# A change to a kernel

A Trainium2 kernel in Tile. Each change is traced through the code before it is run; then its result is given, and at the end why.

## The inputs

From the reference program:

~~~python
D_MODEL = 1024
BATCH = 1
SEQ = 2048
DEPTH = 1
N_META = 16
BLOCK = 128
PAD = BLOCK - N_META
HEAD_DIM = 64
SB_HEADS = 8
SB_WIDTH = SB_HEADS * HEAD_DIM
SWA_Q_HEADS = 16
SWA_KV_HEADS = 2
SWA_GROUP = SWA_Q_HEADS // SWA_KV_HEADS
SWA_WIDTH = SWA_Q_HEADS * HEAD_DIM
SWA_KV_WIDTH = SWA_KV_HEADS * HEAD_DIM
WINDOW = 128
ROPE_THETA = 10000.0
RMS_EPS = 1e-6
SPLITS = (SB_WIDTH, SB_WIDTH, SB_WIDTH, SWA_WIDTH, SWA_KV_WIDTH, SWA_KV_WIDTH, SB_WIDTH, SWA_WIDTH, D_MODEL, D_MODEL)
IN_COLS = sum(SPLITS)
kernel_name = "hybrid_stickbreak_swa_sink_gated"
_drawn_inputs = setup_inputs
def setup_inputs(seed: int = 0) -> dict:
    key = jax.random.key(seed)
    ks = jax.random.split(key, 10)
    f32 = jnp.float32
    x = jax.random.normal(ks[0], (BATCH, SEQ, D_MODEL), f32)
    meta_tokens = jax.random.normal(ks[1], (N_META, D_MODEL), f32)
    norm_gain = 1.0 + 0.02 * jax.random.normal(ks[2], (DEPTH, D_MODEL), f32)
    w_in = jax.random.normal(ks[3], (DEPTH, D_MODEL, IN_COLS), f32) * D_MODEL ** -0.5
    w_branch_sb = jax.random.normal(ks[4], (DEPTH, SB_WIDTH, D_MODEL), f32) * SB_WIDTH ** -0.5
    w_branch_swa = jax.random.normal(ks[5], (DEPTH, SWA_WIDTH, D_MODEL), f32) * SWA_WIDTH ** -0.5
    w_out = jax.random.normal(ks[6], (DEPTH, D_MODEL, D_MODEL), f32) * D_MODEL ** -0.5
    attn_sinks = jax.random.normal(ks[7], (DEPTH, SWA_Q_HEADS), f32)
    final_norm_gain = 1.0 + 0.02 * jax.random.normal(ks[8], (D_MODEL,), f32)
    return {"x": x, "meta_tokens": meta_tokens, "norm_gain": norm_gain, "w_in": w_in,
            "w_branch_sb": w_branch_sb, "w_branch_swa": w_branch_swa, "w_out": w_out,
            "attn_sinks": attn_sinks, "final_norm_gain": final_norm_gain}
def setup_inputs(seed=0):
    import zlib
    import numpy as np
    out = dict(_drawn_inputs(seed))
    spreads = {}
    factors = {'meta_tokens': 4.942, 'norm_gain': 8.0, 'attn_sinks': 8.0, 'final_norm_gain': 3.0}
    for name, (base, spread) in spreads.items():
        noise = np.random.default_rng([zlib.crc32(name.encode()), seed]).standard_normal(out[name].shape)
        drawn = base * np.exp(spread * noise) if base else spread * noise
        out[name] = __import__('jax').numpy.asarray(drawn.astype(out[name].dtype))
    for name, factor in factors.items():
        out[name] = (out[name] * factor).astype(out[name].dtype)
    return out
~~~

## The kernel

This version passes the check below.

~~~python
from contextlib import ExitStack
import concourse.bass as bass
import concourse.tile as tile
from concourse import mybir
from concourse._compat import with_exitstack
F32 = mybir.dt.float32
F32R = mybir.dt.float32r
I32 = mybir.dt.int32
AF = mybir.ActivationFunctionType
ALU = mybir.AluOpType
AX = mybir.AxisListType
PSUM = bass.MemoryType.PSUM
DRAM = bass.MemoryType.DRAM
P = 128
D = 1024
KT = D // P
SEQ = 2048
NM = 16
GT = 512
RW = GT + NM
NB = SEQ // P
EPS = 1e-6
LT = 5
XS = 4
QB = 4
MID = 3
XP = (3, 7)
HS = True
SR = 1.05
ULAG = 3
AB = 6
QW = 6.0
C_SBQ, C_SBK, C_SBV, C_SWQ, C_SWK, C_SWV, C_SBZ, C_SWZ, C_GSB, C_GSW = (
    0, 512, 1024, 1536, 2560, 2688, 2816, 3328, 4352, 5376)
def f32(ap):
    return ap.bitcast(F32)
@with_exitstack
def tile_kernel(ctx, tc, x, xt, meta, metat, gain, w_in, w_sb, w_sw, w_out, sinks, fgain,
                cost, sint, ident_c, sel_c, out):
    nc = tc.nc
    V, A, G, T = nc.vector, nc.scalar, nc.gpsimd, nc.tensor
    def DMA(dst, src):
        nc.sync.dma_start(*(t.bitcast(F32) if t.dtype == F32R else t for t in (dst, src)))
    ctx.enter_context(tc.manual_schedule(engines={mybir.EngineType.PE}))
    cp = ctx.enter_context(tc.tile_pool(name="const", bufs=1, side="left"))
    dp = ctx.enter_context(tc.tile_pool(name="dram", bufs=1, space=DRAM))
    pp = ctx.enter_context(tc.tile_pool(name="ps", bufs=1, space=PSUM))
    def ps(tag):
        return pp.tile([P, 512], F32, tag=tag, name="ps_" + tag, bufs={"g": 2, "z": 2, "zm": 1, "t": 2, "o": 1}[tag])
    A.preload_act_table_set("natural_log_exp_and_others")
    ident = cp.tile([P, P], F32, name="ident")
    DMA(ident, ident_c)
    gn = cp.tile([P, KT], F32, name="gn")
    DMA(gn, gain.rearrange("o (k p) -> p (o k)", p=P))
    sel = cp.tile([P, 2, P], I32, name="sel")
    skb = cp.tile([P, 16], F32, name="skb")
    def late_consts():
        for i in range(2):
            DMA(sel[:, i, :], sel_c)
        DMA(skb, sinks.to_broadcast([P, 16]))
    vm = cp.tile([P, 4, 2, P], F32R, name="vm")
    wm = [cp.tile([P, GT], F32R, name=f"wm{i}") for i in range(2)]
    vn = cp.tile([P, 4], F32, name="vn")
    vf = cp.tile([P, 16], F32, name="vf")
    mx = cp.tile([P, KT, 48], F32R, name="mx")
    for t in (vm, mx):
        V.memset(f32(t), 0.0)
    def dram(name, shape, dt=F32):
        return dp.tile(shape, dt, tag=name, name=name)
    qd = [[dram(f"qd{p}_{g}", [2, P, GT], F32R) for g in range(4)] for p in range(4)]
    kd = [[dram(f"kd{p}_{g}", [2, P, GT + (NM if g == 3 else 0)], F32R) for g in range(4)] for p in range(4)]
    vd = [[dram(f"vd{p}_{g}", [2, P, 4, P], F32R) for g in range(4)] for p in range(4)]
    zs = [[dram(f"zs{p}_{g}", [P, GT]) for g in range(4)] for p in range(4)]
    zw = [[dram(f"zw{p}_{g}", [P, GT]) for g in range(4)] for p in range(8)]
    gs = [[dram(f"gs{p}_{g}", [P, GT]) for g in range(4)] for p in range(8)]
    gw = [[dram(f"gw{p}_{g}", [P, GT]) for g in range(4)] for p in range(8)]
    od = [[dram(f"od{p}_{g}", [P, GT]) for g in range(4)] for p in range(4)]
    ow = [[dram(f"ow{p}_{g}", [P, GT]) for g in range(4)] for p in range(8)]
    ksv = dram("ksv", [P, 4, P], F32R)
    vsv = dram("vsv", [P, 2 * P], F32R)
    vsplit, hsplit = [False], [True]
    def split(h, l, src):
        if hsplit[0]:
            A.copy(h, src)
        else:
            G.tensor_scalar(h, src, 1.0, 1.0, op0=ALU.mult, op1=ALU.mult)
        (V if vsplit[0] else G).tensor_tensor(l, src, f32(h), op=ALU.subtract)
    def evac_split(h, l, acc, scale=1.0):
        A.activation(h, acc, AF.Copy, scale=scale)
        V.scalar_tensor_tensor(l, acc, scale, f32(h), op0=ALU.mult, op1=ALU.subtract)
    def rsqrt(r, ssq, pool):
        V.tensor_scalar(ssq, ssq, 1.0 / D, EPS, op0=ALU.mult, op1=ALU.add)
        A.activation(r, ssq, AF.Ln)
        A.activation(r, r, AF.Exp, scale=-0.5)
        t = pool.tile([P, 4], F32, tag="nwt", name="nwt", bufs=2)[:r.shape[0], :r.shape[1]]
        V.tensor_tensor(t, r, r, op=ALU.mult)
        V.tensor_tensor(t, t, ssq, op=ALU.mult)
        V.tensor_scalar(t, t, -0.5, 1.5, op0=ALU.mult, op1=ALU.add)
        V.tensor_tensor(r, r, t, op=ALU.mult)
    clock = [0.0]
    def weave(main, side, ratio, credit=0.0):
        for c in main:
            clock[0] += c
            credit = min(credit + c * ratio, 6.0)
            while credit > 0:
                n = next(side, None)
                if n is None:
                    credit = float("-inf")
                    break
                if n == 0:
                    credit = 0.0
                    break
                credit -= n
        return credit
    def chain(*gens):
        for g in gens:
            yield from g
    def drain(*gens):
        for _ in chain(*gens):
            pass
    wp = ctx.enter_context(tc.tile_pool(name="w", bufs=1, side="right"))
    kept = {}
    put_off, ready = [], {}
    def weights(c0, w=w_in):
        if c0 in ready:
            return ready.pop(c0)
        n = w.shape[2]
        wh, wl = (wp.tile([P, KT, P], F32R, tag=t, name=t, bufs=3)[:, :n, :] for t in ("wh", "wl"))
        key = w.name, c0
        if key in kept:
            for t, k in zip((wh, wl), kept.pop(key)):
                DMA(t, k)
            return wh, wl
        raw = wp.tile([P, KT, P], F32, tag="raw", name="raw", bufs=2)[:, :n, :]
        DMA(raw, w[c0 // P])
        split(wh, wl, raw)
        kept[key] = [dram(f"{t}_{w.name}_{c0}", [P, n, P], F32R) for t in "hl"]
        for t, k in zip((wh, wl), kept[key]):
            if put_off is None:
                DMA(k, t)
            else:
                put_off.append((k, t))
        return wh, wl
    cst = ExitStack()
    def rings():
        lp = cst.enter_context(tc.tile_pool(name="cl", bufs=1, side="left"))
        return lambda dt=F32R: lp.tile([P, GT], dt, tag="L", name="ringl", bufs=32)
    def gated(src, zz, k, g, ring, stg):
        a, b = stg(), stg()
        DMA(a, src[k][g])
        DMA(b, zz[k][g])
        V.tensor_tensor(a, a, b, op=ALU.mult)
        h, l = ring(), ring()
        A.copy(h, a)
        V.tensor_tensor(l, a, f32(h), op=ALU.subtract)
        return h, l
    def finish(ringl, osw, first):
        cp = cst.enter_context(tc.tile_pool(name="wb", bufs=1, side="right"))
        banks = iter(range(1 << 30))
        def bank():
            return ps("gzt"[next(banks) % 3])
        def ringr(dt=F32R):
            return cp.tile([P, GT], dt, tag="R", name="ringr", bufs=32)
        def small(tag, bufs):
            return cp.tile([P, GT], F32, tag=tag, name=tag, bufs=bufs)
        fg = cp.tile([P, D], F32, name="fg")
        DMA(fg, fgain.to_broadcast([P, D]))
        def project(acc, ws, ox):
            nk = len(ox)
            for k in range(nk):
                (wh, wl), (h, l) = ws, ox[k]
                T.matmul(acc, lhsT=wh[:, k, :], rhs=h, start=k == 0, stop=False)
                T.matmul(acc, lhsT=wh[:, k, :], rhs=l, start=False, stop=False)
                T.matmul(acc, lhsT=wl[:, k, :], rhs=h, start=False, stop=k == nk - 1)
        for half, groups in enumerate(halves):
            part, merged, wo = {}, {}, {}
            def out_weights(k, ch):
                raw = small("a", AB)
                DMA(raw, w_out[0, k * P:(k + 1) * P, ch * GT:(ch + 1) * GT])
                h, l = wo[k, ch] = ringr(), ringr()
                A.copy(h, raw)
                V.tensor_tensor(l, raw, f32(h), op=ALU.subtract)
            osw2 = {}
            ws_of = {}
            order = [(d, g) for ds in ([0, 1, 2], *([d] for d in range(3, 8))) for g in groups for d in ds]
            for d, g in order:
                if d == 4 and g == groups[0]:
                    osb = {(k, g): gated(od, zs, k, g, ringr, lambda: small("a", AB)) for g in groups for k in range(4)}
                if d not in ws_of:
                    ws_of[d] = first if half == d == 0 else weights(d * P, w_sw)
                ws = ws_of[d]
                acc = bank()
                project(acc, ws, [osw[k, g] for k in range(8)])
                gt = small("gt", 3)
                DMA(gt, gw[d][g])
                part[d, g] = ringr(F32)
                V.tensor_tensor(part[d, g], acc, gt, op=ALU.mult)
            for d in range(8):
                ws = weights(d * P, w_sb)
                for g in groups:
                    acc = bank()
                    project(acc, ws, [osb[k, g] for k in range(4)])
                    gt = small("gt", 3)
                    DMA(gt, gs[d][g])
                    V.tensor_tensor(gt, acc, gt, op=ALU.mult)
                    V.tensor_tensor(gt, gt, part[d, g], op=ALU.add)
                    mh, ml = merged[d, g] = ringl(), ringl()
                    A.copy(mh, gt)
                    V.tensor_tensor(ml, gt, f32(mh), op=ALU.subtract)
                out_weights(d, 0)
            for k in range(KT):
                out_weights(k, 1)
            for g in groups:
                for t0 in range(0, 4, 2):
                    res, ssq = {}, {}
                    for ch in range(2):
                        cs = slice(ch * GT, (ch + 1) * GT)
                        for t in (t0, t0 + 1):
                            row = g * GT + t * P
                            if ch == 0:
                                res[t] = cp.tile([P, D], F32, tag="xr", name="res", bufs=3)
                                DMA(res[t], x[row:row + P, :])
                            acc = bank()
                            ts = slice(t * P, (t + 1) * P)
                            for k in range(KT):
                                (mh, ml), (wh, wl) = merged[k, g], wo[k, ch]
                                T.matmul(acc, lhsT=mh[:, ts], rhs=wh, start=k == 0, stop=False)
                                T.matmul(acc, lhsT=mh[:, ts], rhs=wl, start=False, stop=False)
                                T.matmul(acc, lhsT=ml[:, ts], rhs=wh, start=False, stop=k == KT - 1)
                            r = res[t][:, cs]
                            V.tensor_tensor(r, acc, r, op=ALU.add)
                            sq = cp.tile([P, GT], mybir.dt.bfloat16, tag="a", name="sq", bufs=AB)
                            if ch == 0:
                                ssq[t] = cp.tile([P, 2], F32, tag="ssq", name="ssq2", bufs=4)
                            A.activation(sq, r, AF.Square, accum_out=ssq[t][:, ch:ch + 1])
                    for t in (t0, t0 + 1):
                        row = g * GT + t * P
                        V.tensor_tensor(ssq[t][:, 0:1], ssq[t][:, 0:1], ssq[t][:, 1:2], op=ALU.add)
                        rs = cp.tile([P, 1], F32, tag="rs", name="rs2", bufs=4)
                        rsqrt(rs, ssq[t][:, 0:1], cp)
                        for ch in range(2):
                            cs = slice(ch * GT, (ch + 1) * GT)
                            V.scalar_tensor_tensor(res[t][:, cs], res[t][:, cs], rs, fg[:, cs], op0=ALU.mult, op1=ALU.mult)
                            if (half, g, t) == (1, groups[1], 3):
                                DMA(out[row:row + P, cs], res[t][:, cs])
                        if (half, g, t) != (1, groups[1], 3):
                            DMA(out[row:row + P, :], res[t])
                if half == 0:
                    g2 = halves[1][g - groups[0]]
                    osw2.update({(k, g2): gated(ow, zw, k, g2, ringl, lambda: small("a", AB)) for k in range(8)})
            osw = osw2
    fst = ExitStack()
    xp = fst.enter_context(tc.tile_pool(name="x", bufs=1, side="right"))
    tp = fst.enter_context(tc.tile_pool(name="tmp", bufs=1, side="right"))
    xh, xl = {}, {}
    def tmp(dt=F32, rows=P):
        return tp.tile([rows, GT], dt, tag="tmp", name="tmp", bufs=7)
    def ring_x(dt=F32):
        return tp.tile([P, GT], dt, tag="xs", name="xs", bufs=XS)
    def sums():
        return tp.tile([P, 2, 4], F32, tag="ssq", name="ssq", bufs=2)
    def squares(src, rows, n):
        ssq = sums()
        for i in range(n):
            for f in range(2):
                t = ring_x()
                DMA(t[:rows], src[i * rows:(i + 1) * rows, f * GT:(f + 1) * GT])
                A.activation(t[:rows], t[:rows], AF.Square, accum_out=ssq[:rows, f, i:i + 1])
        return ssq
    def scales(ssq, rows, n):
        V.tensor_tensor(ssq[:rows, 0, :n], ssq[:rows, 0, :n], ssq[:rows, 1, :n], op=ALU.add)
        rs = tp.tile([P, 4], F32, tag="rs", name="rs", bufs=2)
        rsqrt(rs[:rows, :n], ssq[:rows, 0, :n], tp)
        return rs
    def spread(rs, rows, n):
        acc = ps("t")
        for i in range(n):
            T.transpose(acc[:, i * rows:(i + 1) * rows], rs[:rows, i:i + 1].to_broadcast([rows, P]), ident[:rows, :rows])
        return acc[:, :n * rows]
    def group_scales(g):
        return scales(squares(x[g * GT:(g + 1) * GT, :], P, 4), P, 4)
    def scale_rows(rs, rb=None):
        if rb is None:
            rb = tp.tile([P, GT], F32, tag="rb", name="rb", bufs=1)
        A.copy(rb, spread(rs, P, 4))
        return rb
    def x_tiles(key, n):
        xh[key] = xp.tile([P, KT, GT], F32R, tag=f"xh{n}", name="xh")
        xl[key] = xp.tile([P, KT, GT], F32R, tag=f"xl{n}", name="xl")
    def normal(g, k, t, rb):
        V.scalar_tensor_tensor(t, t, gn[:, k:k + 1], rb, op0=ALU.mult, op1=ALU.mult)
        A.copy(xh[g][:, k, :], t)
        yield
        V.tensor_tensor(xl[g][:, k, :], t, f32(xh[g][:, k, :]), op=ALU.subtract)
    def prep(g, rs):
        x_tiles(g, g % 2)
        rb = scale_rows(rs)
        for k in range(KT):
            t = ring_x()
            DMA(t, xt[g, k])
            drain(normal(g, k, t, rb))
    def prep_meta(rs):
        t = ring_x()[:, :KT * NM].rearrange("p (k t) -> p k t", k=KT)
        DMA(t, metat.rearrange("(k p) t -> p k t", p=P))
        rows = spread(rs, NM, 1)
        V.tensor_tensor(t, t, gn.unsqueeze(2).to_broadcast([P, KT, NM]), op=ALU.mult)
        V.tensor_tensor(t, t, rows.unsqueeze(1).to_broadcast([P, KT, NM]), op=ALU.mult)
        A.copy(mx[:, :, 0:NM], t)
        V.tensor_tensor(mx[:, :, 32:], t, f32(mx[:, :, 0:NM]), op=ALU.subtract)
    def gemm(acc, w, g, pm=None):
        wh, wl = w
        for k in range(KT):
            T.matmul(acc, lhsT=wh[:, k, :], rhs=xh[g][:, k, :], start=k == 0, stop=False)
            T.matmul(acc, lhsT=wh[:, k, :], rhs=xl[g][:, k, :], start=False, stop=False)
            T.matmul(acc, lhsT=wl[:, k, :], rhs=xh[g][:, k, :], start=False, stop=k == KT - 1)
            if k < KT - 1 or pm is not None:
                yield 0.65
        if pm is not None:
            gemm_meta(pm, w)
    def gemm_meta(pm, w):
        for k in range(KT):
            for t in w:
                T.matmul(pm[:48, :P], lhsT=mx[:, k, :], rhs=t[:, k, :], start=k == 0 and t is w[0],
                         stop=k == KT - 1 and t is w[1])
    def meta_sum(pm):
        t = tmp(rows=NM)[:, :P]
        A.copy(t, pm[32:48, :P])
        V.tensor_tensor(t, pm[0:NM, :P], t, op=ALU.add)
        return t
    def meta_cols(ms, bank="zm"):
        tr = ps(bank)
        T.transpose(tr[:, :NM], ms, ident[:NM, :NM])
        return tr[:, :NM]
    def col_tile(w, g, use, first=False):
        acc = ps("g")
        pm = ps("zm") if first else None
        yield from gemm(acc, w, g, pm)
        use(g, acc, None if pm is None else meta_sum(pm))
        yield 0.65
    def sb_k(p):
        def use(g, acc, ms):
            h, l = tmp(F32R), tmp(F32R)
            evac_split(h, l, acc)
            for i, t in enumerate((h, l)):
                DMA(kd[p][g][i][:, :GT], t)
            if ms is not None:
                def later():
                    mc = meta_cols(ms, "zm" if p != 1 else "t")
                    h, l = tmp(F32R)[:, :NM], tmp(F32R)[:, :NM]
                    A.copy(h, mc)
                    V.tensor_tensor(l, mc, f32(h), op=ALU.subtract)
                    for i, t in enumerate((h, l)):
                        DMA(kd[p][3][i][:, GT:], t)
                pending.append(later)
        return weights(C_SBK + p * P), use, True
    def sb_q(p):
        def use(g, acc, ms):
            h, l = tmp(F32R), tmp(F32R)
            evac_split(h, l, acc, 0.125)
            DMA(qd[p][g][0], h)
            DMA(qd[p][g][1], l)
        return weights(C_SBQ + p * P), use, False
    def to_rows(acc, hv, lv):
        t = tmp()
        A.copy(t, acc)
        def later():
            tr = ps("zm")
            for i in range(4):
                T.transpose(tr[:, i * P:(i + 1) * P], t[:, i * P:(i + 1) * P], ident)
            evac_split(hv, lv, tr.rearrange("p (b a d) -> p b a d", b=4, a=2))
        return later
    def meta_rows(ms, hv, lv):
        mv = ms.rearrange("p (a d) -> p a d", a=2)
        A.copy(hv, mv)
        V.tensor_tensor(lv, mv, f32(hv), op=ALU.subtract)
    pending, soon = [], []
    def flush(queue):
        todo = queue[:]
        del queue[:]
        for f in todo:
            f()
    def flush_all():
        while soon or pending:
            flush(soon)
            flush(pending)
    def sb_v(p):
        def use(g, acc, ms):
            t, d = tmp(), tmp()
            A.copy(t, acc)
            V.tensor_tensor(d[:, :GT - 1], t[:, 1:], acc[:, :GT - 1], op=ALU.subtract)
            f0 = p % 2 * 8
            A.copy(vf[:, f0 + g % 2 * 4:f0 + g % 2 * 4 + 4], t.rearrange("p (b q) -> p b q", b=4)[:, :, 0])
            def join(nxt):
                V.tensor_tensor(d[:, GT - 1:], nxt, t[:, GT - 1:], op=ALU.subtract)
                if g % 2 == 0:
                    A.copy(vn[:, p:p + 1], t[:, 0:1])
            def rows():
                tr = ps("zm")
                for i in range(4):
                    T.transpose(tr[:, i * P:(i + 1) * P], d[:, i * P:(i + 1) * P], ident)
                vt = tp.tile([P, 4, 2, P], F32R, tag="vt", name="vt", bufs=1)
                evac_split(vt[:, :, :, 0:64], vt[:, :, :, 64:128], tr.rearrange("p (b a d) -> p b a d", b=4, a=2))
                DMA(vd[p][g].rearrange("a p b d -> p b a d"), vt)
            def firsts():
                tr = ps("zm")
                T.transpose(tr[:8, :P], vf[:, f0:f0 + 8], ident)
                vb = tmp(F32R)[:8, :2 * P].rearrange("p (a d) -> p a d", a=2)
                meta_rows(tr[:8, :P], vb[:, :, 0:64], vb[:, :, 64:128])
                DMA(vm[64 + 4 * g:72 + 4 * g, p], vb)
            def meta():
                mc = meta_cols(ms)
                m = tmp()
                mv, md = m[:, :NM + 1], m[:, 32:32 + NM]
                G.memset(mv[:, NM:], 0.0)
                A.copy(mv[:, :NM], mc)
                V.tensor_tensor(md, mv[:, 1:], mv[:, :NM], op=ALU.subtract)
                join(mv[:, 0:1])
                def turned():
                    tr = ps("t")
                    T.transpose(tr[:NM, :P], md, ident)
                    meta_rows(tr[:NM, :P], vm[0:NM, p, :, 0:64], vm[0:NM, p, :, 64:128])
                    A.copy(vm[32:32 + NM, p], f32(vm[0:NM, p]))
                    rows()
                soon.append(turned)
            if ms is None:
                join(vn[:, p:p + 1] if g % 2 else vf[:, f0 + 4:f0 + 5])
            pending.append(rows if ms is None else meta)
            if g % 2 == 0:
                pending.append(lambda: soon.append(firsts))
        return weights(C_SBV + p * P), use, "back"
    def gate(c0, dst, silu):
        def use(g, acc, ms):
            e = tmp()
            A.activation(e, acc, AF.Sigmoid)
            if silu:
                V.tensor_tensor(e, acc, e, op=ALU.mult)
            DMA(dst[g], e)
        return weights(c0), use, False
    def tiles_by_tile(makes, groups, meta=False):
        for mk in makes:
            w, use, wants = mk()
            for n, g in enumerate(reversed(groups) if wants == "back" else groups):
                yield from lagged(col_tile(w, g, use, meta and wants and n == 0))
    def by_group(ts, groups, meta=False):
        for n, g in enumerate(groups):
            for w, use, wants in ts:
                yield from lagged(col_tile(w, g, use, meta and wants and n == 0))
    def lagged(gen):
        for n, c in enumerate(gen):
            yield c
            if n in (1, 6):
                flush(soon if n == 1 else pending)
    def window(half, groups, sp):
        kk = sp.tile([P, 4, 9 * P], F32R, name="kk")
        vv = sp.tile([P, 9, 2, P], F32R, name="vv")
        ct = sp.tile([P, 2 * GT], F32, name="ct")
        sn = sp.tile([P, 2 * GT], F32, name="sn")
        DMA(ct, cost[:, groups[0] * GT:(groups[0] + 2) * GT])
        DMA(sn, sint[:, groups[0] * GT:(groups[0] + 2) * GT])
        if half == 0:
            cm = sp.tile([P, NM], F32, name="cm")
            sm = sp.tile([P, NM], F32, name="sm")
            DMA(cm, cost[:, SEQ:])
            DMA(sm, sint[:, SEQ:])
            V.memset(f32(kk[:, :, 8 * P:]), 0.0)
            V.memset(f32(vv[:, 8]), 0.0)
        else:
            DMA(kk[:, :, 8 * P:], ksv)
            DMA(vv[:, 8].rearrange("p a d -> p (a d)"), vsv)
        def rope(acc, c, s, t, u, scale):
            for o in range(0, P, 64):
                A.activation(u[o:o + 32], acc[o + 32:o + 64], AF.Copy, scale=scale)
                A.activation(u[o + 32:o + 64], acc[o:o + 32], AF.Copy, scale=scale)
            V.scalar_tensor_tensor(t, acc, scale, c, op0=ALU.mult, op1=ALU.mult)
            V.tensor_tensor(u, u, s, op=ALU.mult)
            G.tensor_tensor(t, t, u, op=ALU.add)
        def put_k(t, c0, n):
            cs = slice(c0, c0 + n)
            for a in range(2):
                r = slice(64 * a, 64 * a + 64)
                o = slice(64 - 64 * a, 128 - 64 * a)
                for d in (r, o):
                    A.copy(kk[d, 2 * a, cs], t[r])
                for d in (r, o):
                    V.tensor_tensor(kk[d, 2 * a + 1, cs], t[r], f32(kk[r, 2 * a, cs]), op=ALU.subtract)
        def cols(n):
            return slice(n * GT, (n + 1) * GT)
        def sw_k():
            def use(g, acc, ms):
                n = g - groups[0]
                t = tmp()
                rope(acc, ct[:, cols(n)], sn[:, cols(n)], t, tmp(), 1.0)
                put_k(t, n * GT, GT)
                if ms is not None:
                    def later():
                        t, u = (tmp()[:, :NM] for _ in range(2))
                        rope(meta_cols(ms), cm, sm, t, u, 1.0)
                        put_k(t, 8 * P, NM)
                    pending.append(later)
            return weights(C_SWK), use, True
        def sw_v():
            def use(g, acc, ms):
                n = g - groups[0]
                rows = to_rows(acc, vv[:, 4 * n:4 * n + 4, :, 0:64], vv[:, 4 * n:4 * n + 4, :, 64:128])
                def later():
                    rows()
                    if ms is not None:
                        meta_rows(ms, vv[:NM, 8, :, 0:64], vv[:NM, 8, :, 64:128])
                    if half == 0 and n == 0:
                        DMA(ksv, kk[:, :, 0:P])
                        DMA(vsv, vv[:, 0].rearrange("p a d -> p (a d)"))
                pending.append(later)
            return weights(C_SWV), use, True
        qs = {}
        def sw_q(p):
            def use(g, acc, ms):
                n = g - groups[0]
                t = tmp()
                rope(acc, ct[:, cols(n)], sn[:, cols(n)], t, tmp(), 0.125)
                q = sp.tile([P, 2, GT], F32R, tag="q", name="q", bufs=QB)
                for a in range(2):
                    r = slice(64 * a, 64 * a + 64)
                    o = slice(64 - 64 * a, 128 - 64 * a)
                    A.copy(q[r, a, :], t[r])
                    V.tensor_tensor(q[o, a, :], t[r], f32(q[r, a, :]), op=ALU.subtract)
                qs[p, g] = q, clock[0] + QW
            return weights(C_SWQ + p * P), use, False
        def scores(s, g, i, st):
            kv = s // 2
            blk = 4 * (g - groups[0]) + i
            sc = sp.tile([P, 4, P + 1], F32, tag="sc", name="sc", bufs=4)
            edge = half == 0 and blk == 7
            if edge:
                G.memset(sc, -1e30)
            G.tensor_copy(sc[:, :, P], skb[:, 4 * s:4 * s + 4])
            for pr in range(2):
                acc = ps("z")
                av = acc.rearrange("p (a c k) -> p a c k", a=2, c=2)
                for a in range(2):
                    lq = qs[2 * s + pr, g][0][:, a, i * P:(i + 1) * P]
                    for hl in range(2):
                        T.matmul(acc[:, a * 256:(a + 1) * 256], lhsT=lq,
                                 rhs=kk[:, 2 * kv + hl, blk * P:(blk + 2) * P], start=hl == 0, stop=hl == 1)
                nk = NM if edge else P
                A.copy(sc[:, 2 * pr:2 * pr + 2, :nk], av[:, :, 1, :nk])
                V.copy_predicated(sc[:, 2 * pr:2 * pr + 2, :P], sel, av[:, :, 0, :])
            nm, den = (sp.tile([P, 4], F32, tag=t, name=t, bufs=2) for t in ("nm", "den"))
            V.tensor_reduce(nm, sc, op=ALU.max, axis=AX.X, negate=True)
            for hh in range(4):
                A.activation(sc[:, hh, :], sc[:, hh, :], AF.Exp, bias=nm[:, hh:hh + 1], accum_out=den[:, hh:hh + 1])
            V.reciprocal(den, den)
            V.tensor_tensor(sc[:, :, :P], sc[:, :, :P], den.unsqueeze(2).to_broadcast([P, 4, P]), op=ALU.mult)
            st["sc"] = sc
        dv = []
        def differences(b):
            w = tmp().rearrange("p (b a d) -> p b a d", b=2, a=2)
            V.tensor_tensor(w, f32(vv[:, b:b + 2]), f32(vv[:, b + 1:b + 3]), op=ALU.subtract)
            t = tmp()[:, :2 * P].rearrange("p (b a d) -> p b a d", b=2, a=2)
            V.tensor_tensor(t, w[:, :, :, 0:64], w[:, :, :, 64:], op=ALU.add)
            d = ring_x(F32R).rearrange("p (b a d) -> p b a d", b=2, a=2)
            A.copy(d[:, :, :, 0:64], t)
            V.tensor_tensor(d[:, :, :, 64:], t, f32(d[:, :, :, 0:64]), op=ALU.subtract)
            dv.extend([d[:, 0], d[:, 1]])
        def turn(s, g, i, st):
            tr = ps("t")
            for hh in range(4):
                T.transpose(tr[:, hh * P:(hh + 1) * P], st["sc"][:, hh, :P], ident)
            ph, pl, ch, cl = (sp.tile([P, 4, P], F32R, tag=t, name=t, bufs=1) for t in ("ph", "pl", "ch", "cl"))
            evac_split(ph, pl, tr.rearrange("p (a k) -> p a k", a=4))
            for full, cur in ((ph, ch), (pl, cl)):
                G.affine_select(out=cur, in_=f32(full), pattern=[[0, 4], [-1, P]],
                                compare_op=ALU.is_ge, fill=0.0, base=0, channel_multiplier=1)
            st["p"] = (ph, pl, ch, cl)
        def values(s, g, i, st):
            kv = s // 2
            blk = 4 * (g - groups[0]) + i
            if i == 0:
                os_[0] = sp.tile([P, 2, GT], F32, tag="os", name="os", bufs=1)
            o = ps("o")
            vc, vp = dv[blk][:, kv, :], vv[:, blk + 1, kv, :]
            ph, pl, ch, cl = (t.rearrange("p a k -> p (a k)") for t in st["p"])
            for j, (lv, rp) in enumerate(((vp, ph), (vp, pl), (vc, ch), (vc, cl))):
                T.matmul(o, lhsT=lv, rhs=rp, start=j == 0, stop=j == 3)
            t = tmp(rows=64)
            A.copy(t, o[64:128])
            ov = o[0:64].rearrange("p (b a q) -> p b a q", b=2, a=2)
            tv = t.rearrange("p (b a q) -> p b a q", b=2, a=2)
            for a in range(2):
                V.tensor_tensor(os_[0][64 * a:64 * a + 64, :, i * P:(i + 1) * P],
                                ov[:, :, a, :], tv[:, :, a, :], op=ALU.add)
            if i == 3:
                for pr in range(2):
                    DMA(ow[2 * s + pr][g], os_[0][:, pr, :])
        os_ = [None]
        ending = []
        def attend():
            units = [(s, g, i, {}) for s in range(4) for g in groups for i in range(4)]
            n = len(units)
            for u in range(n + ULAG):
                if u >= ULAG:
                    turn(*units[u - ULAG])
                yield 1.25
                if u < n:
                    last = 2 * units[u][0] + 1, units[u][1]
                    while last not in qs or (clock[0] < qs[last][1] and not ending):
                        yield 0
                    scores(*units[u])
                    if u < 4:
                        differences(2 * u)
                    yield 0.9
                if u >= ULAG:
                    values(*units[u - ULAG])
        return sw_k, sw_v, sw_q, attend, ending
    def stick(groups, bp):
        kt, vc = {}, {}
        rows_of = {}
        for g in groups:
            w = wm[g % 2]
            G.memset(f32(w), 1.0)
            G.affine_select(out=w, in_=f32(w), pattern=[[-1, 4], [0, P]], compare_op=ALU.is_equal, fill=0.0,
                            base=-64 - 4 * g, channel_multiplier=1)
        av_todo = []
        def load_kv(h, g):
            p, a = divmod(h, 2)
            r = slice(64 * a, 64 * a + 64)
            if h not in kt:
                kt[h] = bp.tile([P, (4 - groups[0]) * GT + NM], F32R, tag="k", name="kt", bufs=2)
            for c in range(g, 4):
                if (h, c) in vc:
                    continue
                c0 = (c - groups[0]) * GT
                cs = slice(c0, c0 + GT + (NM if c == 3 else 0))
                DMA(kt[h][0:64, cs], kd[p][c][0][r])
                DMA(kt[h][64:128, cs], kd[p][c][1][r])
                v = vc[h, c] = bp.tile([P, 4, P], F32R, tag="v", name="vc", bufs=5)
                DMA(v, vd[p][c][a])
        def load_q(h, g):
            p, a = divmod(h, 2)
            r = slice(64 * a, 64 * a + 64)
            q1 = bp.tile([P, GT], F32R, tag="q1", name="q1", bufs=2)
            q2 = bp.tile([P, GT], F32R, tag="q2", name="q2", bufs=2)
            for t in range(2):
                DMA(q1[64 * t:64 * t + 64], qd[p][g][t][r])
                DMA(q2[64 * t:64 * t + 64], qd[p][g][1 - t][r])
            return q1, q2
        state = {}
        def row(h, g, n, j):
            if n == j == 0:
                load_kv(h, g)
                state[h, g] = {"q": load_q(h, g), "last": {}}
            st = state[h, g]
            last = st["last"]
            b0 = 4 * (g + n) + j
            nb = min(4, NB - b0)
            end = b0 + nb == NB
            w = nb * P + (NM if end and nb < 4 else 0)
            k0 = (b0 - 4 * groups[0]) * P
            own = end and nb == 4
            z = ps("z")
            zm = ps("zm") if own else None
            for t, qt in enumerate(st["q"]):
                lq = qt[:, j * P:(j + 1) * P]
                T.matmul(z[:, :w], lhsT=lq, rhs=kt[h][:, k0:k0 + w], start=t == 0, stop=t == 1)
                if own:
                    T.matmul(zm[:, :NM], lhsT=lq, rhs=kt[h][:, k0 + w:k0 + w + NM], start=t == 0, stop=t == 1)
            r = bp.tile([P, RW], F32, tag="row", name="row", bufs=12)
            A.activation(r[:, :w], z[:, :w], AF.Sigmoid, scale=-1.0)
            if own:
                A.activation(r[:, w:w + NM], zm[:, :NM], AF.Sigmoid, scale=-1.0)
                w += NM
            if n == 0:
                G.affine_select(out=r[:, :P], in_=r[:, :P], pattern=[[1, P]], compare_op=ALU.is_ge,
                                fill=1.0, base=-1, channel_multiplier=-1)
            V.tensor_tensor_scan(r[:, :w], r[:, :w], r[:, :w], last[j] if n else 1.0, op0=ALU.mult, op1=ALU.min)
            last[j] = r[:, w - 1:w]
            rows_of[h, g, n, j] = r
        def turn(h, g, n, i):
            i = 3 - i if n == 0 else i
            nr = i + 1 if n == 0 else 4
            tr = ps("t")
            for j in range(nr):
                k0 = (i - j) % 4 * P
                T.transpose(tr[:, j * P:(j + 1) * P], rows_of[h, g, n - (j > i), j][:, k0:k0 + P], ident)
            m = nr * P
            wh = bp.tile([P, GT], F32R, tag="wh", name="wth", bufs=3)
            wl = bp.tile([P, GT], F32R, tag="wl", name="wtl", bufs=3)
            evac_split(wh[:, :m], wl[:, :m], tr[:, :m])
            av_todo.append((h, g, vc[h, g + n][:, i, :], wh[:, :m], wl[:, :m], n == 0 and i == 3, i == (0 if g == 3 else 3) and g + n == 3))
        def turn_meta(h, g):
            p, a = divmod(h, 2)
            tr = ps("zm")
            for j in range(4):
                T.transpose(tr[:NM, j * P:(j + 1) * P], rows_of[h, g, 3 - g, j][:, GT - P * j:GT - P * j + NM], ident)
            w = wm[g % 2]
            evac_split(w[0:NM], w[32:32 + NM], tr[:NM])
            av_todo.append((h, g, vm[:, p, a, :], w, None, False, False))
        def values():
            h, g, v, wh, wl, first, last = av_todo.pop(0)
            st = state[h, g]
            if first:
                st["o"] = ps("o")
            o = st["o"]
            n = wh.shape[1]
            for r in (wh, wl):
                if r is not None:
                    T.matmul(o[:, :n], lhsT=v, rhs=r, start=first and r is wh, stop=last and r is wl)
            if last:
                p, a = divmod(h, 2)
                t = tmp(rows=64)
                A.copy(t, o[64:128])
                V.tensor_tensor(t, o[0:64], t, op=ALU.add)
                DMA(od[p][g][64 * a:64 * a + 64], t)
            return 0.22 if wl is None else 0.43
        steps = [(h, g, n, j) for h in range(8) for g in reversed(groups) for n in range(4 - g) for j in range(4)]
        n = len(steps)
        turned = []
        for s in range(n + LT + 3):
            if s < n:
                row(*steps[s])
                yield 0.45
            t = s - LT
            if 0 <= t < n:
                if sum(steps[t][1:3]) == steps[t][3] == 3:
                    turn_meta(*steps[t][:2])
                    turned.append(s)
                    yield 0.43
                turn(*steps[t])
                turned.append(s)
                yield 0.43
            while av_todo and turned[0] < s - 1:
                del turned[0]
                yield values()
    sbt = [lambda p=p, f=f: f(p) for f, p in ((sb_k, 0), (sb_k, 1), (sb_q, 0), (sb_v, 0), (sb_v, 1), (sb_q, 1),
                                              (sb_k, 2), (sb_v, 2), (sb_q, 2), (sb_k, 3), (sb_v, 3), (sb_q, 3))]
    gts = ([lambda p=p: gate(C_SBZ + p * P, zs[p], True) for p in range(4)]
           + [lambda p=p: gate(C_SWZ + p * P, zw[p], True) for p in range(8)]
           + [lambda p=p: gate(C_GSB + p * P, gs[p], False) for p in range(8)]
           + [lambda p=p: gate(C_GSW + p * P, gw[p], False) for p in range(8)])
    halves = ([2, 3], [0, 1])
    g0, g1 = halves[0]
    with (tc.tile_pool(name="start", bufs=1, side="left") as bp,
          tc.manual_schedule(engines={mybir.EngineType.DVE, mybir.EngineType.Activation, mybir.EngineType.SP})):
        hsplit[0] = vsplit[0] = True
        raws, accs, ms = [], {}, [None] * 3
        def unscaled(g, k, t):
            DMA(t, xt[g, k])
            uh, ul = xh["u", g][:, k, :], xl["u", g][:, k, :]
            A.activation(uh, t, AF.Copy, scale=gn[:, k:k + 1])
            V.scalar_tensor_tensor(ul, t, gn[:, k:k + 1], f32(uh), op0=ALU.mult, op1=ALU.subtract)
        def wide(g, i):
            t = bp.tile([P, D], F32, tag="row0", name="row0", bufs=3)
            DMA(t, x[g * GT + i * P:g * GT + (i + 1) * P, :])
            return t
        def square(t, ssq, i):
            A.activation(t, t, AF.Square, accum_out=ssq[:, 0, i:i + 1])
        def products(g, n, tag):
            accs[g, n] = ps(tag)
            drain(gemm(accs[g, n], ts[n][0], ("u", g)))
        def meta_product(n):
            pm = ps("zm")
            gemm_meta(pm, ts[n][0])
            ms[n] = meta_sum(pm)
        def out_of(g, n, rb):
            t = tmp()
            V.tensor_tensor(t, accs[g, n], rb, op=ALU.mult)
            yield
            ts[n][1](g, t, ms[n] if g == g0 else None)
        def in_turns(*gens):
            live = list(gens)
            while live:
                live = [i for i in live if next(i, i) is not i]
        ts = [sbt[0]()]
        x_tiles(("u", g0), 1)
        for k in range(KT):
            raws.append(bp.tile([P, GT], F32, tag="raw0", name="raw0", bufs=KT))
            unscaled(g0, k, raws[k])
        ts.extend([sbt[2](), sbt[1]()])
        products(g0, 0, "g")
        products(g0, 1, "g")
        ssq0, ssq1 = sums(), sums()
        for t in (ssq0, ssq1):
            V.memset(t, 0.0)
        rows = [wide(g0, i) for i in range(3)]
        for i, t in enumerate(rows):
            square(t, ssq0, i)
        rows = [ring_x() for _ in range(2)]
        for f, t in enumerate(rows):
            DMA(t, x[g0 * GT + 3 * P:g0 * GT + 4 * P, f * GT:(f + 1) * GT])
        for f, t in enumerate(rows):
            A.activation(t, t, AF.Square, accum_out=ssq0[:, f, 3:4])
        rs = scales(ssq0, P, 4)
        products(g0, 2, "z")
        xh["u", g1] = bp.tile([P, KT, GT], F32R, tag="uh", name="uh")
        xl["u", g1] = bp.tile([P, KT, GT], F32R, tag="ul", name="ul")
        for k in range(KT):
            if k == 2:
                rb0 = scale_rows(rs, bp.tile([P, GT], F32, tag="rb0", name="rb0"))
            unscaled(g1, k, bp.tile([P, GT], F32, tag="raw1", name="raw1", bufs=4))
        rsm = scales(squares(meta, NM, 1), NM, 1)
        prep_meta(rsm)
        products(g1, 0, "z")
        x_tiles(g0, 0)
        rows = [wide(g1, i) for i in range(3)]
        for k in range(0, KT, 2):
            in_turns(*(normal(g0, j, raws[j], rb0) for j in (k, k + 1)))
            if 2 <= k < 5:
                square(rows[k // 2 - 1], ssq1, k // 2 - 1)
        square(rows[2], ssq1, 2)
        square(wide(g1, 3), ssq1, 3)
        meta_product(0)
        products(g1, 1, "o")
        meta_product(2)
        in_turns(*(out_of(g0, n, rb0) for n in range(2)))
        hsplit[0] = False
        ready[C_SWK] = weights(C_SWK)
        rs = scales(ssq1, P, 4)
        products(g1, 2, "t")
        rb1 = scale_rows(rs)
        ready[C_SWV] = weights(C_SWV)
        for k, t in put_off:
            DMA(k, t)
        x_tiles(g1, 1)
        new = [ring_x() for _ in range(4)]
        for k, t in enumerate(new):
            DMA(t, xt[g1, k])
        in_turns(out_of(g0, 2, rb0), normal(g1, 0, new[0], rb1))
        for k in range(1, KT):
            if k >= 4:
                new.append(ring_x())
                DMA(new[k], xt[g1, k])
        in_turns(*(normal(g1, j, new[j], rb1) for j in (1, 2)))
        in_turns(*(normal(g1, j, new[j], rb1) for j in (3, 4)))
        in_turns(*(normal(g1, j, new[j], rb1) for j in (5, 6, 7)))
    put_off = None
    for n in range(3):
        drain(out_of(g1, n, rb1))
    for half, groups in enumerate(halves):
        with tc.tile_pool(name=f"swa{half}", bufs=1, side="left") as sp:
            m = half == 0
            vsplit[0] = True
            if not m:
                ts = [mk() for mk in sbt[:3]]
                rs = rs1
            if not m:
                drain(by_group(ts[:2], groups[:1]))
                prep(groups[1], rs)
                drain(by_group(ts[2:], groups[:1]), by_group(ts, groups[1:]))
            if m:
                late_consts()
            sw_k, sw_v, sw_q, attend, ending = window(half, groups, sp)
            q = [[lambda p=p: sw_q(p) for p in (2 * s, 2 * s + 1)] for s in range(4)]
            steps = [(s, g) for s in range(4) for g in groups]
            if m:
                drain(by_group([sw_k(), sw_v()], groups, m))
            else:
                drain(tiles_by_tile([sw_k, sw_v], groups))
            drain(tiles_by_tile(q[0], groups[:1]), tiles_by_tile(sbt[3:4], groups, m))
            main = chain(*[chain(tiles_by_tile(q[s], [g]), tiles_by_tile(sbt[3 + j:4 + j], groups, m))
                           for j, (s, g) in enumerate(steps) if j], tiles_by_tile([sbt[11], *gts[:2]], groups, m))
            side = attend()
            weave(main, side, 4 * 2.15 / 20.8 * SR)
            ending.append(1)
            drain(side)
            flush_all()
        with tc.tile_pool(name=f"sb{half}", bufs=1, side="left") as bp:
            vsplit[0] = False
            side = stick(groups, bp)
            drain(tiles_by_tile(gts[2:3], groups))
            if half == 0:
                rs0, rs1 = (group_scales(g) for g in halves[1])
            n_mid = 22 if half == 0 else 20
            cost_sb = 8 * sum(4 * (4 - g) for g in groups) * 1.31 + 16 * 0.75
            weave(tiles_by_tile(gts[3:3 + n_mid], groups), side, cost_sb / (n_mid * 10.4))
            drain(side)
        if half == 0:
            ts = [mk() for mk in gts[3 + n_mid:]]
            drain(by_group(ts, groups[:1]), by_group(ts[:1], groups[1:]))
            prep(halves[1][0], rs0)
            drain(by_group(ts[1:], groups[1:]))
        else:
            ringl = rings()
            osw = {}
            todo = [(k, g) for k in range(8) for g in halves[0]]
            for mk in gts[3 + n_mid:]:
                if mk is gts[-1]:
                    with tc.manual_schedule(engines={mybir.EngineType.Activation}):
                        drain(tiles_by_tile([mk], groups))
                        A.preload_act_table_set("natural_log_exp_and_others")
                else:
                    drain(tiles_by_tile([mk], groups))
                for k, g in todo[:4]:
                    osw[k, g] = gated(ow, zw, k, g, ringl, tmp)
                del todo[:4]
            for k, g in todo:
                osw[k, g] = gated(ow, zw, k, g, ringl, tmp)
    first = weights(0, w_sw)
    fst.close()
    finish(ringl, osw, first)
    cst.close()
_OUT = (2048, 1024)
def kernel(**inputs):
    import numpy as np
    import concourse.bacc as bacc
    from concourse.bass_utils import run_bass_kernel_spmd
    a = {k: np.asarray(v) for k, v in inputs.items()}
    half = 32
    inv = np.power(10000.0, (-np.arange(half, dtype=np.float32) / np.float32(half)).astype(np.float64)).astype(np.float32)
    pos = np.arange(SEQ + NM - 1, -1, -1, dtype=np.float32)
    ang = (pos[None, :] * inv[:, None]).astype(np.float64)
    sin = np.sin(ang).astype(np.float32)
    q = np.arange(P)
    def col_tiles(w):
        return w.reshape(w.shape[0] // P, P, w.shape[1] // P, P).transpose(2, 1, 0, 3)
    arrays = {
        "x": a["x"][0, ::-1],
        "xt": a["x"][0, ::-1].reshape(4, GT, KT, P).transpose(0, 2, 3, 1),
        "meta": a["meta_tokens"][::-1],
        "metat": a["meta_tokens"][::-1].T,
        "gain": a["norm_gain"],
        "w_in": col_tiles(a["w_in"][0]),
        "w_sb": col_tiles(a["w_branch_sb"][0]),
        "w_sw": col_tiles(a["w_branch_swa"][0]),
        "w_out": a["w_out"],
        "sinks": a["attn_sinks"],
        "fgain": a["final_norm_gain"][None],
        "cost": np.tile(np.cos(ang).astype(np.float32), (4, 1)),
        "sint": np.tile(np.concatenate([-sin, sin]), (2, 1)),
        "ident": np.eye(P, dtype=np.float32),
        "sel": (q[None, :] >= q[:, None]).astype(np.int32),
    }
    arrays = {k: np.ascontiguousarray(v) for k, v in arrays.items()}
    nc = bacc.Bacc("TRN2", target_bir_lowering=False, num_devices=1)
    args = [nc.dram_tensor(f"in_{k}", v.shape, mybir.dt.from_np(v.dtype), kind="ExternalInput").ap()
            for k, v in arrays.items()]
    args.append(nc.dram_tensor("out_0", _OUT, F32, kind="ExternalOutput").ap())
    with tile.TileContext(nc, schedule_with_timeline_sim=True) as tc:
        tile_kernel(tc, *args)
    r = run_bass_kernel_spmd(nc, [{f"in_{k}": v for k, v in arrays.items()}], core_ids=[0])
    return np.ascontiguousarray(r.results[0]["out_0"].reshape(_OUT)[::-1])[None]
~~~

## The check

Each version is built for the chip and then run in the instruction-level simulator with its race detector on. The run must end, and the outputs must be finite and agree with the reference within bounds. A version can fail by a data race, a semaphore race, a deadlock, NaN or inf, wrong values, a read of memory that it has not written, or a refusal by the build. The simulator fills memory that was never written with NaN and refuses most reads of bytes that still belong to an earlier tile. Tile gives a tile its slot at its first write; tiles of one tag take their slots in the order in which the code first writes them, while other ready work may be reordered; a deadlock over slots is found when the kernel is built. The race detector takes semaphore waits and drains, with what follows from them, as order. Queue order serves between TensorE's matmuls and transposes, except in the row-tile case below; on another engine it does not order a compute instruction's write after an earlier compute instruction's read, whatever the distance. It also counts as data races, when nothing orders them, two engines on one PSUM bank and 32-partition quadrant, reads included; two matmuls from different row tiles of one tiling mode into one bank and quadrant; and two Pool instructions in which different Q7 cores both read or both write the same 16 partitions, the cores being counted from each operand's start partition. A wait on an engine's compute instruction covers its earlier compute instructions. Most reads of SBUF or PSUM bytes last written under another tensor's name are refused, padding included.

## Change 1, to the kernel above

~~~diff
--- before.py
+++ after.py
@@ -751,8 +751,8 @@
             t = bp.tile([P, D], F32, tag="row0", name="row0", bufs=3)
             DMA(t, x[g * GT + i * P:g * GT + (i + 1) * P, :])
             return t
-        def square(t, ssq, i):
-            A.activation(t, t, AF.Square, accum_out=ssq[:, 0, i:i + 1])
+        def square(t, ssq, i, f=0):
+            A.activation(t, t, AF.Square, accum_out=ssq[:, f, i:i + 1])
         def products(g, n, tag):
             accs[g, n] = ps(tag)
             drain(gemm(accs[g, n], ts[n][0], ("u", g)))
@@ -787,7 +787,7 @@
         for f, t in enumerate(rows):
             DMA(t, x[g0 * GT + 3 * P:g0 * GT + 4 * P, f * GT:(f + 1) * GT])
         for f, t in enumerate(rows):
-            A.activation(t, t, AF.Square, accum_out=ssq0[:, f, 3:4])
+            square(t, ssq0, 3, f)
         rs = scales(ssq0, P, 4)
         products(g0, 2, "z")
         xh["u", g1] = bp.tile([P, KT, GT], F32R, tag="uh", name="uh")
@@ -803,26 +803,25 @@
         rows = [wide(g1, i) for i in range(3)]
         for k in range(0, KT, 2):
             in_turns(*(normal(g0, j, raws[j], rb0) for j in (k, k + 1)))
-            if 2 <= k < 5:
+            if k == 2:
+                meta_product(0)
+            if k:
                 square(rows[k // 2 - 1], ssq1, k // 2 - 1)
-        square(rows[2], ssq1, 2)
         square(wide(g1, 3), ssq1, 3)
-        meta_product(0)
         products(g1, 1, "o")
         meta_product(2)
+        hsplit[0] = False
+        ready.update({c: weights(c) for c in (C_SWK, C_SWV)})
+        new = [ring_x() for _ in range(4)]
+        for k, t in enumerate(new):
+            DMA(t, xt[g1, k])
         in_turns(*(out_of(g0, n, rb0) for n in range(2)))
-        hsplit[0] = False
-        ready[C_SWK] = weights(C_SWK)
         rs = scales(ssq1, P, 4)
         products(g1, 2, "t")
         rb1 = scale_rows(rs)
-        ready[C_SWV] = weights(C_SWV)
         for k, t in put_off:
             DMA(k, t)
         x_tiles(g1, 1)
-        new = [ring_x() for _ in range(4)]
-        for k, t in enumerate(new):
-            DMA(t, xt[g1, k])
         in_turns(out_of(g0, 2, rb0), normal(g1, 0, new[0], rb1))
         for k in range(1, KT):
             if k >= 4:
~~~

### Trace

1. The diff, hunk by hunk.
 - `square` gains `f=0`, the middle index of `ssq[:, f, i:i+1]`.
 - The two half-row squares of g0 now call `square(t, ssq0, 3, f)`.
 - In the `normal` loop, `meta_product(0)` (bank "zm", one `tmp`) moves to k == 2. `square(rows[2], ...)` moves to k == 6.
 - `hsplit[0] = False` and both `weights` calls (tags "raw", "wh", "wl", appends to `put_off`) move ahead of `in_turns(out_of(g0, 0), out_of(g0, 1))`.
 - The four `new` tiles (tag "xs") and their DMAs move ahead of that same line. The `put_off` loop stays after it.

2. `square`. The old line was `accum_out=ssq0[:, f, 3:4]`. With i = 3 and f = 0, 1 the new call gives `ssq[:, f, 3:4]`. Calls without f still write column (0, i). The instructions are identical, so nothing changes.

3. The normal loop. k runs 0, 2, 4, 6. The old code squared rows[0] at 2, rows[1] at 4, and rows[2] after the loop. The new one squares rows[0], rows[1], rows[2] at 2, 4, 6. Tag "row0" has 3 slots, and `wide(g1, 3)` needs the slot of rows[0], which is squared at k = 2, before the DMA in code. Scalar writes `ssq1[:, 0, 0..3]`, each column once, over the earlier `V.memset(t, 0.0)`. No fault here.

4. `meta_product(0)` earlier. Does it read `mx` before it is written? `prep_meta(rsm)` stands above, and writes columns 0:16 and 32:48 over a memset. On TensorE the order stays products(g1, 0), meta_product(0), products(g1, 1), meta_product(2), since no other matmul stands in the loop. "zm" has one slot: meta_product(2) waits for the A.copy and V add of the first `meta_sum`, both earlier in the code. The "tmp" order is still meta_sum 0, meta_sum 2, then `out_of`. This closes.

5. The `new` tiles. "xs" has XS = 4 slots. Earlier tiles are 2 half rows, 2 from `squares(meta, NM, 1)`, 1 in `prep_meta`: five. new[0..3] are numbers 6 to 9 and take the slots of numbers 2 to 5. Their last readers are squares on Scalar and the prep_meta operations, all earlier in code and independent of the weights. So these four DMAs can start on SP.

6. The moved `weights(C_SWK)`. Tags "wh" and "wl" have `bufs=3`. Tiles 1 to 3 are those of ts[0] (sb_k(0)), ts[1] (sb_q(0)), ts[2] (sb_k(1)). C_SWK is tile 4 and needs the slots of ts[0]; C_SWV is tile 5 and needs those of ts[1].
 Neither key is in `ready` or `kept`, so the raw path runs. "raw" has 2 slots: C_SWK needs the raw of ts[1] split, C_SWV that of ts[2]. Both were split long before.
 With `hsplit` False the high part is written by `G.tensor_scalar`. With `vsplit` True the low part is written by `V.tensor_tensor(l, src, f32(h), ...)`.

7. Who still reads the tiles of ts[0]? TensorE does so in products(g0, 0), products(g1, 0) and meta_product(0), all issued above. One more reader remains: within the start block `put_off` is a list, so `put_off.append((k, t))` deferred the saving DMA of ts[0]'s wh and wl. They are issued by `for k, t in put_off: DMA(k, t)`, on SP, as the first two entries. A slot is released only after all accessors, so tile 4 cannot be written before those two DMAs have read tile 1.

8. Does the order before the change allow this? The start block has `manual_schedule` for DVE, Activation and SP, so those run in code order.
 Vector before: out_of(g0, 0) and out_of(g0, 1), low split of C_SWK, scales, low split of C_SWV.
 SP before: kd and qd stores of those out_of, raw C_SWK, raw C_SWV, put_off[0], put_off[1], and so on.
 The C_SWK split waits for put_off[0..1]. SP reaches them after the kd and qd stores, whose Vector work stands ahead of the split. Everything can advance: no cycle.

9. The same after the change.
 Vector: low split of C_SWK, low split of C_SWV, then `V.tensor_tensor(t, accs[g, n], rb, op=ALU.mult)` for n = 0 and 1, then the low parts in `evac_split`.
 SP: raw C_SWK, raw C_SWV, new[0..3], `DMA(kd[p][g][i][:, :GT], t)` twice, `DMA(qd...)` twice, then put_off[0], put_off[1].
 Follow the waits:
 - the C_SWK split on Vector waits for the slots of ts[0]'s wh (through G's high part) and wl;
 - those wait for put_off[0] and put_off[1] on SP;
 - SP must first issue the kd stores of out_of(g0, 0);
 - the kd high store waits for `A.activation(h, acc, ...)`, whose input t is the Vector multiply of out_of;
 - that multiply stands behind the C_SWK split on Vector.
 The chain closes on itself.

10. Can anything break the ring? GpSimd is outside the manual schedule and may be reordered, but G's high write needs the same slot. Vector cannot take the out_of multiply early, since DVE is in the manual set. SP cannot take put_off early, for the same reason. `tmp` with 7 buffers has room, but does not matter. A fourth "wh"/"wl" slot does not exist: `bufs=3`. The "wh" in `stick` is another pool. The ring stands on every schedule the code allows. C_SWV would meet the same ring, needing put_off[2..3].

11. Remaining places. `out_of(g0, 2)`, `normal(g1, 0, new[0], rb1)` and the later `new` loads keep their order. Banks: accs[g1, 1] in "o" and accs[g1, 2] in "t" are as before. Shapes and operands are unchanged, so no build rule on operands is touched.

12. Weighing. Steps 2 to 5 change nothing that matters. Step 9 gives a certain circular wait between Vector's split of the fourth weight tile and the deferred SP stores that free its slot. It should be met when slots are assigned at build, before any values can be compared. The forecast is a deadlock.

Verdict before the run: it deadlocks (chance of passing: 4 in 100).

### Result

The version deadlocked.

~~~text
DeadlockException: Deadlock detected!
Tile raw_1064 (needed by I-1065, InstDMACopy from kernel.py::43) is waiting for a slot of tag 'raw' (without tag= or offset=, a tile's tag is its name) of pool 'w' (bufs=2); all of that tag's slots are held by raw_662, raw_670.
Tile wh_660 (needed by I-664, InstTensorScalarPtr from kernel.py::86) is waiting for a slot of tag 'wh' (without tag= or offset=, a tile's tag is its name) of pool 'w' (bufs=3); all of that tag's slots are held by wh_304, wh_346, wh_354.
If the tiles on a line above must be live at the same time, raise bufs= for their tag or give some of them another tag.
  line 935, in kernel: with tile.TileContext(nc, schedule_with_timeline_sim=True) as tc:
~~~

## Trying a fix

Step 9 already found this ring: `wh_660`, the high part of C_SWK written by `I-664`, waits for `wh_304`, a slot its `put_off` stores still hold. `raw_662` and `raw_670` stay unsplit, so `raw_1064` waits too. The three old weight pairs must be stored before the moved `weights` calls.

~~~diff
--- before.py
+++ after.py
@@ -812,4 +812,7 @@
         meta_product(2)
         hsplit[0] = False
+        for k, t in put_off:
+            DMA(k, t)
+        put_off.clear()
         ready.update({c: weights(c) for c in (C_SWK, C_SWV)})
         new = [ring_x() for _ in range(4)]
~~~

The six old stores now stand on SP ahead of the raw loads and the kd and qd stores, and read tiles split long before, so slots of ts[0] and ts[1] come free without `out_of`. `clear` prevents double saving; the four new entries still go out in the later loop, so the second half finds them written. No tile or space is added. The remaining risk is a second fault in the early `new` loads or `meta_product(0)`; both recount cleanly, so passing is likely. Chance of passing: 88 in 100.

The patched version passed the check.

The run confirms that saving the old pairs first ends the deadlock and that the change's early weight splits and `new` loads hold together; it was not run on a chip. The patch cures the fault. The try's "three old weight pairs must be stored" is too much: tiles 4 and 5 need two pairs saved. The third store pair just puts the raw loads further back on SP.

## Why change 1 failed

Step 9 has the ring. The deciding rule is that a slot is freed only after all its accessors, deferred saves included, while `manual_schedule` holds Vector and SP to code order. Before the change, the Vector multiplies of `out_of` stood ahead of the split, so SP could issue the kd and qd stores and then the saves that free the slots.

On a chip. The build stops while the instructions are being ordered, so no program exists and nothing reaches a chip.

The trace in hindsight. The forecast was right. Steps 7 and 9 decided it, and both hold: the deferred saves as last readers of the tiles of `ts[0]`, then the ring through the kd store and the Vector multiply. The message confirms the wait for a "wh" slot; it does not print the kd store or the Vector multiply. Step 10's forecast that `C_SWV` would meet the same ring is not shown separately, since the patched version moves all the old saves at once.

To carry over. When a tile's first write moves earlier in a block under `manual_schedule`, list every access to the earlier tile that holds its slot, deferred DMAs included, and check that none sits on its queue behind work that now waits for the new tile.
